# A change to a kernel

A Trainium2 kernel in raw Bass. Each change is traced through the code before it is run; then its result is given, and at the end why.

## The inputs

From the reference program:

~~~python
D_MODEL = 1024
BATCH = 1
SEQ = 256
DEPTH = 2
N_MIXERS = 2
N_HEADS = 16
HEAD_DIM = 64
NSA_KV_GROUPS = 4
NSA_Q_PER_GROUP = N_HEADS // NSA_KV_GROUPS
CMP_BLOCK = 32
CMP_STRIDE = 16
CMP_HIDDEN = 256
SEL_BLOCK = 64
SEL_TOPK = 16
SEL_Q_CHUNK = 64
WINDOW = 512
Q_BLOCK = 128
NUM_BUCKETS = 32
MAX_DISTANCE = 128
D_FF = 2816
RMS_EPS = 1e-6
NEG_INF = -1e30
FORCED_SCORE = 1e9
Q_DIM = N_HEADS * HEAD_DIM
KV_DIM = NSA_KV_GROUPS * HEAD_DIM
NSA_IN_DIM = Q_DIM + 6 * KV_DIM + 3 * N_HEADS
FOX_IN_DIM = 3 * Q_DIM + N_HEADS
N_NSA_LAYERS = (DEPTH + 1) // 2
N_FOX_LAYERS = DEPTH // 2
kernel_name = "nsa_fox_macaron_sandwich_hybrid"
_drawn_inputs = setup_inputs
def setup_inputs(seed: int = 0) -> dict:
    key = jax.random.key(seed)
    ks = jax.random.split(key, 16)
    nrm = lambda k, shape, fan_in: jax.random.normal(k, shape, jnp.float32) * (fan_in ** -0.5)
    dh = HEAD_DIM
    return {
        "x": jax.random.normal(ks[0], (BATCH, SEQ, D_MODEL), jnp.float32),
        "norm_g": 1.0 + 0.05 * jax.random.normal(ks[1], (DEPTH, 6, D_MODEL), jnp.float32),
        "ffn_w_gate": nrm(ks[2], (DEPTH, 2, D_MODEL, D_FF), D_MODEL),
        "ffn_w_up": nrm(ks[3], (DEPTH, 2, D_MODEL, D_FF), D_MODEL),
        "ffn_w_down": nrm(ks[4], (DEPTH, 2, D_FF, D_MODEL), D_FF),
        "rel_bias": 0.5 * jax.random.normal(ks[5], (NUM_BUCKETS, N_HEADS), jnp.float32),
        "nsa_w_in": nrm(ks[6], (N_NSA_LAYERS, D_MODEL, NSA_IN_DIM), D_MODEL),
        "nsa_cmp_pe": 0.1 * jax.random.normal(ks[7], (N_NSA_LAYERS, 2, CMP_BLOCK, dh), jnp.float32),
        "nsa_cmp_w1": nrm(ks[8], (N_NSA_LAYERS, 2, CMP_BLOCK * dh, CMP_HIDDEN), CMP_BLOCK * dh),
        "nsa_cmp_b1": 0.01 * jax.random.normal(ks[9], (N_NSA_LAYERS, 2, CMP_HIDDEN), jnp.float32),
        "nsa_cmp_w2": nrm(ks[10], (N_NSA_LAYERS, 2, CMP_HIDDEN, dh), CMP_HIDDEN),
        "nsa_w_out": nrm(ks[11], (N_NSA_LAYERS, Q_DIM, D_MODEL), Q_DIM),
        "fox_w_in": nrm(ks[12], (N_FOX_LAYERS, D_MODEL, FOX_IN_DIM), D_MODEL),
        "fox_b_f": 2.0 + 0.1 * jax.random.normal(ks[13], (N_FOX_LAYERS, N_HEADS), jnp.float32),
        "fox_w_out": nrm(ks[14], (N_FOX_LAYERS, Q_DIM, D_MODEL), Q_DIM),
    }
def setup_inputs(seed=0):
    import zlib
    import numpy as np
    out = dict(_drawn_inputs(seed))
    spreads = {}
    factors = {'nsa_cmp_b1': 6.62, 'fox_b_f': 30.544}
    for name, (base, spread) in spreads.items():
        noise = np.random.default_rng([zlib.crc32(name.encode()), seed]).standard_normal(out[name].shape)
        drawn = base * np.exp(spread * noise) if base else spread * noise
        out[name] = __import__('jax').numpy.asarray(drawn.astype(out[name].dtype))
    for name, factor in factors.items():
        out[name] = (out[name] * factor).astype(out[name].dtype)
    return out
~~~

## The kernel

This version passes the check below. Parts that the changes do not touch are left out, as marked.

~~~python
from contextlib import ExitStack
import numpy as np
import concourse.bass as bass
from concourse import mybir
F32 = mybir.dt.float32
F32R = mybir.dt.float32r
ALU = mybir.AluOpType
ACT = mybir.ActivationFunctionType
AX = mybir.AxisListType
P = 128
D = 1024
S = 256
KT = D // P
TT = S // P
FF = 2816
UC = 256
NCH = FF // UC
H = 16
DH = 64
G = 4
CB, CS = 32, 16
NC = (S - CB) // CS + 1
# ... lines 23 to 27 left out
RING = 4
# ... lines 29 to 31 left out
SCORES = S + P
KINDS = ["ffn", "nsa", "ffn", "ffn", "fox", "ffn"]
# ... lines 34 to 50 left out
C_ID, C_MASK, C_VALID, C_A1, C_A2, C_R, C_NEG, C_SEL = 0, 128, 384, 386, 402, 418, 420, 436
C_FOLD = C_SEL + P
C_END = C_FOLD + 64
# ... lines 54 to 81 left out
def trunk(nc, x, norm_g, w_gate, w_up, w_down, rel_bias, nsa_in, cmp_pe, cmp_w1, cmp_b1, cmp_w2,
          nsa_out, fox_in, fox_bf, fox_out, consts, onehots, out, scratch):
    with ExitStack() as ctx:
        def sb(name, shape, dt=F32):
            return ctx.enter_context(nc.sbuf_tensor(name, shape, dt))
        def sem(name):
            return ctx.enter_context(nc.semaphore(name))
# ... lines 89 to 104 left out
        normed = sb("normed", [P, TT, D])
# ... lines 106 to 109 left out
        kF = big[:, 0:2048].rearrange("p (k n) -> p k n", k=KT)
        vF = big[:, 2048:4096].rearrange("p (t n) -> p t n", t=TT)
        bias = sb("bias", [P, H, S])
        kcv = work[:, 0:1024].rearrange("p (r g t) -> p r g t", r=2, g=2)
        kN = sb("kN", [P, 2, 2, S])
        kX = sb("kX", [P, 2, 2, S])
        vN = sb("vN", [P, 2, TT, S])
        qT = sb("qT", [P, KT, S])
# ... lines 118 to 121 left out
        flat = sb("flat", [P, 1024])
# ... lines 123 to 136 left out
        cst = sb("cst", [P, C_END])
        tab = sb("tab", [NB + 1, H])
        small = sb("small", [36, P])
        smallT = sb("smallT", [P, 36])
        vec = sb("vec", [H, SCORES])
        gate_e = work[0:48, 1024:1024 + S]
        gateT = work[0:48, 1024 + S:1024 + 2 * S]
        hid_part = work[:, 1024:1024 + HID]
        gate = sb("gate", [P, TT, 48])
# ... lines 146 to 154 stand in the diff
        ms_half = sb("ms_half", [P, 4 * NSUB])
        ms = sb("ms", [P, 4 * NSUB])
        rstd = sb("rstd", [P, 4 * NSUB])
# ... lines 158 to 162 left out
        cmx = sb("cmx", [P, TT, H])
        csum = sb("csum", [P, TT, H])
        cfac = sb("cfac", [P, TT, H])
        ps = ctx.enter_context(nc.psum_tensor("ps", [P, 8, 512], F32))
        ident = cst[:, C_ID:C_ID + P]
        YB, GB, UB, OB, MB = 0, 4, 5, 6, 7
        CMB = YB + 3
        raw_in = [sem(f"raw_in{i}") for i in range(RING)]
        early_in = [sem(f"early_in{i}") for i in range(2)]
        w_hi, w_lo, unit_done = sem("w_hi"), sem("w_lo"), sem("unit_done")
        res_in = [sem("res0_in"), sem("res1_in")]
        ident_in, part_hi = sem("ident_in"), sem("part_hi")
        gate_cross, up_cross, gate_sum, up_sum = sem("gate_cross"), sem("up_cross"), sem("gate_sum"), sem("up_sum")
        cst_in, gw_in, small_in = sem("cst_in"), sem("gw_in"), sem("small_in")
        tab_in, oh_in, w2_in, bf_in = sem("tab_in"), sem("oh_in"), sem("w2_in"), sem("bf_in")
        gpre_in, gpost_in = sem("gpre_in"), sem("gpost_in")
        half_set = sem("half_set")
        sumsq, mean_ready, rstd_ready = sem("sumsq"), sem("mean_ready"), sem("rstd_ready")
        y_ready, yg_ready, res_ready, normed_ready = (
            sem("y_ready"), sem("yg_ready"), sem("res_ready"), sem("normed_ready"))
        y_half, cross_ready = sem("y_half"), sem("cross_ready")
        res_half, half_sumsq, half_mean = sem("res_half"), sem("half_sumsq"), sem("half_mean")
        xT_ready, xhi_ready, xlo_ready = sem("xT_ready"), sem("xhi_ready"), sem("xlo_ready")
        silu_ready, prod_ready, hhi_ready, hlo_ready = sem("silu_ready"), sem("prod_ready"), sem("hhi_ready"), sem("hlo_ready")
        prodT_mm = sem("prodT_mm")
        ghi_ready, glo_ready = sem("ghi_ready"), sem("glo_ready")
        pre_mm, pre_evac = sem("pre_mm"), sem("pre_evac")
        vec_out, bias_in = sem("vec_out"), sem("bias_in")
        proj_ready = sem("proj_ready")
        w1_in = [sem("w1k_in"), sem("w1v_in")]
        pairs_in = [sem("pairsk_in"), sem("pairsv_in")]
        kx_in = sem("kx_in")
        gates_mm, gate_exp, gate_step, gate_ready, gateT_mm = sem("gates_mm"), sem("gate_exp"), sem("gate_step"), sem("gate_ready"), sem("gateT_mm")
        kcmp_zero = sem("kcmp_zero")
        flat_ready, hid_mm, hid_ready, hidR_zero, hidR_ready = sem("flat_ready"), sem("hid_mm"), sem("hid_ready"), sem("hidR_zero"), sem("hidR_ready")
        cmp_mm, cmp_ready = sem("cmp_mm"), sem("cmp_ready")
        flat_pad, part_mm, part_ready = sem("flat_pad"), sem("part_mm"), sem("part_ready")
        sc_mm, sc_step, sc_logits, sc_exp = sem("sc_mm"), sem("sc_step"), sem("sc_logits"), sem("sc_exp")
        probc_zero, probc_ready, probcT_mm, probcT_ready = sem("probc_zero"), sem("probc_ready"), sem("probcT_mm"), sem("probcT_ready")
        scores_mm, logits_ready, exp_done = sem("scores_mm"), sem("logits_ready"), sem("exp_done")
# ... lines 203 to 210 stand in the diff
        PROJ0 = {"nsa": 0, "fox": 10}
        STAGES = {"nsa": H, "fox": H // 2}
        def norm_index(s, post, t):
# ... lines 214 to 222 left out
        def arrival_of(u):
            return early_in[EARLY[u]] if u in EARLY else raw_in[u % RING]
        def raw_of(u):
            if u in EARLY:
                return big[:, 2048 * EARLY[u]:2048 * EARLY[u] + 2048]
            return raw[:, u % RING, :]
        def bank_of(kind, k):
            if kind == "nsa":
                return (GB, UB)[k] if k < 2 else GB + 2 * (1 - k % 2)
            return GB + k if k < 4 else GB + 2 * (k % 2)
# ... lines 233 to 239 stand in the diff
            return normed[:, k % 2, 0:512].rearrange("p (a n) -> p a n", a=2)
        def wait_output(engine, s, t):
# ... lines 242 to 247 left out
        def _(sp):
            def load(u, a, src):
                if u in EARLY:
                    b = EARLY[u]
                    for n in range(2, NSUB):
                        if u == U0[n] + 1 + b:
                            if KINDS[n - 1] == "nsa":
                                sp.wait_ge(part_mm, 2)
                            elif KINDS[n - 1] == "fox":
                                sp.wait_ge(heads_mm if b else scores_mm, H + H // 2)
                            else:
                                sp.wait_ge(w_lo, U0[n - 1] + 2 + b)
                elif u >= RING:
                    sp.wait_ge(unit_done, u - RING + 1)
                sp.dma_start(raw_of(u).rearrange("p (a n) -> p a n", a=a), src).then_inc(arrival_of(u), 16)
# ... lines 263 to 266 left out
            def load_small():
# ... lines 268 to 274 left out
                for r in range(2):
                    sp.dma_start(gw[:, :, 48 + H * r:48 + H * r + H], fox_in[0][:, 3072:3088].rearrange("(k p) n -> p k n", p=P)).then_inc(gw_in, 16)
                    sp.dma_start(bf[H * r:H * r + H, :], fox_bf[0].rearrange("(h a) -> h a", a=1)).then_inc(bf_in, 16)
# ... lines 278 to 283 left out
            for s, kind in enumerate(KINDS):
                u0 = U0[s]
                if kind == "ffn":
# ... lines 287 to 293 left out
                    for c in range(1, NCH):
                        load_cols(gate_unit(u0, c), w_gate[i, m], c * UC)
                        load_cols(gate_unit(u0, c) + 1, w_up[i, m], c * UC)
                        if 2 <= c < NCH - 1:
                            load_rows(down_unit(u0, c - 2), w_down[i, m], (c - 2) * UC)
                    for c in range(NCH - 3, NCH):
# ... lines 300 to 306 stand in the diff
                        u = u0 + len(cols) + k
                        load_rows(u, wo, k * UC)
            for t in range(TT):
                for cols, signal in ((slice(0, 512), res_half), (slice(512, 1024), res_ready)):
                    sp.wait_ge(signal, TT * (NSUB - 1) + t + 1)
                    sp.dma_start(out[0, t * P:(t + 1) * P, cols], res[:, t, cols]).then_inc(stored, 16)
            sp.wait_ge(stored, 16 * 2 * TT)
        @block.gpsimd
        def _(pool):
            def rstd_of(s, post, t):
                scale = 4.0 if post and KINDS[s] == "ffn" else 1.0
                i = norm_index(s, post, t)
                eps = scale * EPS
                if post or s > 0:
                    pool.wait_ge(half_sumsq, i - 1)
                    nc.gpsimd.tensor_scalar(ms_half[:, i:i + 1], ss_half[:, i:i + 1], scale / D, eps, ALU.mult, ALU.add).then_inc(half_mean, 1)
# ... lines 323 to 325 left out
                nc.gpsimd.tensor_scalar(ms[:, i:i + 1], ss[:, i:i + 1], scale / D, eps, ALU.mult, ALU.add).then_inc(mean_ready, 1)
# ... lines 327 to 333 left out
            def load_gain(s, post):
                i, n = NORM[s]
                dst, signal = (g_post, gpost_in) if post else (g_pre, gpre_in)
# ... lines 337 to 363 left out
            def pair_tokens(kv):
                pool.wait_ge(proj_ready, kv + 3)
                if kv:
                    pool.wait_ge(flat_ready, 1)
                for a in range(2):
                    src = kcv[64 * a:64 * a + 64, kv, :, :]
                    pool.dma_start(pairsv[0:64, a:G:2, :], src).then_inc(pairs_in[kv], 16)
                    pool.dma_start(pairsv[64:128, a:G:2, 0:S - 1], src[:, :, 1:S]).then_inc(pairs_in[kv], 16)
# ... lines 372 to 375 left out
            for r in range(2):
                pool.wait_ge(proj_ready, 5 + r)
                for a in range(2):
                    pool.dma_start(kX[64 * (1 - a):64 * (1 - a) + 64, r, :, :], kN[64 * a:64 * a + 64, r, :, :]).then_inc(kx_in, 16)
# ... lines 380 to 385 left out
            for n in range(H):
                scale_probs(n)
            between_sublayers(1)
            for s in range(2, NSUB):
                load_gain(s, 1)
# ... lines 391 to 402 stand in the diff
        @block.scalar
        def _(act):
            def raw_here(u):
                act.wait_ge(arrival_of(u), arrivals(u))
                if u in EARLY:
                    act.wait_ge(unit_done, u - RING + 1)
            def hi(u):
                if u < NUNITS:
                    raw_here(u)
                    nc.scalar.activation(whi[:, u % RING, :], raw_of(u), ACT.Copy).then_inc(w_hi, 1)
            def hi_part(u, b):
                cols = slice(1024 * b, 1024 * b + 1024)
                if b == 0:
                    raw_here(u)
                nc.scalar.activation(whi[:, u % RING, cols], raw_of(u)[:, cols], ACT.Copy).then_inc(w_hi if b else part_hi, 1)
            def square(s, post, t, b):
                i = norm_index(s, post, t)
                cols = slice(512 * b, 512 * b + 512)
                if post:
                    src = ps[:, YB + 2 * t + b, :]
# ... lines 423 to 426 left out
                else:
                    src = res[:, t, cols]
# ... lines 429 to 438 left out
            def split_x(s, t):
                for b in range(2):
                    i = 4 * s + 2 * t + b
                    act.wait_ge(xT_ready, i + 1)
                    src = ps[:, YB + 2 * t + b, :].rearrange("p (k n) -> p k n", k=4)
# ... lines 444 to 453 left out
            def silu(f, u0, c):
                if c == 0:
# ... lines 456 to 458 left out
                    src = ps[:, GB, :]
                else:
                    act.wait_ge(gate_sum, (NCH - 1) * f + c)
                    src = silu_sb
                nc.scalar.activation(silu_sb, src, ACT.Silu).then_inc(silu_ready, 1)
            def hidden_hi(f, u0, c):
                if c == 0:
                    act.wait_ge(prodT_mm, f + 1)
                    src = ps[:, YB, :]
                else:
                    act.wait_ge(prod_ready, NCH * f + c + 1)
                    src = prod_sb
                if 2 <= c < NCH - 1:
                    act.wait_ge(unit_done, down_unit(u0, c - 2) + 1)
                dst = xhi[:, 0:2, :] if c == NCH - 1 else hhi[:, c % 2, :, :]
                nc.scalar.activation(dst, src.rearrange("p (a n) -> p a n", a=2), ACT.Copy).then_inc(hhi_ready, 1)
            def ffn(s):
# ... lines 476 to 494 left out
                for c in range(2, NCH - 1):
                    hidden_hi(f, u0, c - 1)
                    hi(down_unit(u0, c - 2))
                    columns(c)
                    hi(gate_unit(u0, c + 1) + 1)
                hidden_hi(f, u0, NCH - 2)
                hi(u0 + 30)
                columns(NCH - 1)
# ... lines 503 to 509 stand in the diff
                    b = n % PB
                    act.wait_ge(logits_ready, n + 1)
                    for a in range(2):
                        for t, (c0, c1) in enumerate(((0, P), (P, SCORES))):
                            p_ = prob[b][:, a, c0:c1]
                            last = nc.scalar.activation(p_, p_, ACT.Exp, bias=nmax[:, b, a, t:t + 1], scale=-1.0,
                                                        accum_out=ssum[:, b, a, t:t + 1])
                    last.then_inc(exp_done, 1)
                def heads_hi(k):
                    act.wait_ge(heads_mm, n0 + per * (k + 1))
                    nc.scalar.activation(xhi[:, k, :], ps[:, OB + k % 2, 0:S], ACT.Copy).then_inc(ohi_ready, 1)
                for i in range(N + LAG + 2):
                    if i >= LAG + 2 and (i - LAG - 1) % per == 0:
# ... lines 523 to 528 stand in the diff
            square_x(0)
            for b in range(2):
                hi_part(0, b)
            split_x(0, 0)
            square_x(1)
            hi(1)
            split_x(0, 1)
            for s, kind in enumerate(KINDS):
# ... lines 537 to 539 left out
                else:
                    nproj = 10 if kind == "nsa" else 12
                    def evacuate(k):
                        act.wait_ge(unit_done, u0 + k + 1)
                        bank = bank_of(kind, k)
                        if by_token(kind, k):
                            src = ps[:, bank, :].rearrange("p (a n) -> p a n", a=2)
                            dst = vN[:, k] if kind == "nsa" else vF[:, :, k * UC:(k + 1) * UC]
                            nc.scalar.activation(dst, src, ACT.Copy).then_inc(proj_ready, 1)
                        else:
                            act.wait_ge(proj_ready, PROJ0[kind] + k - 1)
                            scale = DH ** -0.5 if is_query(kind, k) else 1.0
                            nc.scalar.activation(cross_sb(k), cross_of(bank), ACT.Copy, scale=scale).then_inc(cross_ready, 1)
# ... lines 553 to 555 left out
                    def gelu(kv):
                        act.wait_ge(hid_mm, kv + 1)
                        for m in range(2):
                            last = nc.scalar.activation(hid[:, m, :], ps[:, CMB, HID + m * 64:HID + m * 64 + G * NC], ACT.Gelu_apprx_tanh,
# ... lines 560 to 566 stand in the diff
                        if kind == "nsa" and k == 3:
                            act.wait_ge(gates_mm, 1)
                            nc.scalar.activation(gate_e, ps[0:48, YB, 0:S], ACT.Exp, scale=-1.0).then_inc(gate_exp, 1)
# ... lines 570 to 572 left out
                            gelu(0)
                        if kind == "fox" and k == 3:
                            act.wait_ge(f_step, 2)
# ... lines 576 to 587 stand in the diff
                    square(s, 1, 0, b)
                if s + 1 == NSUB:
                    for b in range(2):
# ... lines 591 to 606 left out
        def _(dve):
            def lo(u):
                if u < NUNITS:
                    dve.wait_ge(w_hi, u + 1)
                    nc.vector.tensor_tensor(wlo[:, u % RING, :], raw_of(u), whi[:, u % RING, :].bitcast(F32), ALU.subtract).then_inc(w_lo, 1)
            def lo_part(u, b):
                cols = slice(1024 * b, 1024 * b + 1024)
# ... lines 614 to 620 left out
            def gain_output(s, t, b):
                i = norm_index(s, 1, t)
                cols = slice(512 * b, 512 * b + 512)
# ... lines 624 to 648 left out
            def split_x(s, t):
                for b in range(2):
                    dve.wait_ge(xhi_ready, 4 * s + 2 * t + b + 1)
                    src = ps[:, YB + 2 * t + b, :].rearrange("p (k n) -> p k n", k=4)
# ... lines 653 to 674 left out
            def hidden_lo(f, c):
                dve.wait_ge(hhi_ready, NCH * f + c + 1)
                src = prod_sb if c else ps[:, YB, :]
                hi_, lo_ = (xhi[:, 0:2, :], xlo[:, 0:2, :]) if c == NCH - 1 else (hhi[:, c % 2, :, :], hlo[:, c % 2, :, :])
                nc.vector.tensor_tensor(lo_, src.rearrange("p (a n) -> p a n", a=2), hi_.bitcast(F32), ALU.subtract).then_inc(hlo_ready, 1)
            def ffn(s):
# ... lines 681 to 695 left out
                if s == 0:
                    dve.wait_ge(ghi_ready, 1)
                    nc.vector.tensor_tensor(glo[:, :, :], gw, ghi[:, :, :].bitcast(F32), ALU.subtract).then_inc(glo_ready, 1)
                    dve.wait_ge(pre_mm, 1)
                    nc.vector.tensor_copy(smallT[:, :], ps[:, YB + 1, 0:36])
                    nc.vector.tensor_copy(vec[:, :], ps[0:H, YB + 1, 64:64 + SCORES]).then_inc(pre_evac, 1)
                for c in range(2, NCH - 1):
                    hidden_lo(f, c - 1)
                    lo(down_unit(u0, c - 2))
                    columns(c)
                    lo(gate_unit(u0, c + 1) + 1)
                hidden_lo(f, NCH - 2)
                lo(u0 + 30)
                columns(NCH - 1)
                hidden_lo(f, NCH - 1)
                lo(u0 + 32)
                lo(u0 + 33)
# ... lines 713 to 731 stand in the diff
                    last.then_inc(logits_ready, 1)
                def factors(n):
                    b = n % PB
                    dve.wait_ge(exp_done, n + 1)
                    if kind == "nsa":
                        nc.vector.reciprocal(rsum[:, b], ssum[:, b]).then_inc(rsum_ready, 1)
                        dve.wait_ge(rsum_ready, n + 1)
                        g0 = H * (1 + n % 2) + 2 * (n // 2)
                        g_ = gate[:, :, g0:g0 + 2].rearrange("p t a -> p a t")
                        nc.vector.tensor_tensor(fac[:, b], rsum[:, b], g_, ALU.mult).then_inc(fac_ready, 1)
                    else:
                        nc.vector.reciprocal(fac[:, b], ssum[:, b]).then_inc(fac_ready, 1)
                def probs_T(n):
# ... lines 745 to 748 left out
                    nc.vector.tensor_copy(probT[:, b], ps[:, GB:GB + 2, 0:SCORES]).then_inc(probT_ready, 1)
                def heads_lo(k):
                    dve.wait_ge(ohi_ready, p0 + k + 1)
                    nc.vector.tensor_tensor(xlo[:, k, :], ps[:, OB + k % 2, 0:S], xhi[:, k, :].bitcast(F32),
                                            ALU.subtract).then_inc(olo_ready, 1)
                for i in range(N + LAG + 2):
                    if i < N:
                        logits(n0 + i)
                    if i in after_logits:
                        after_logits[i]()
                    if i == N:
                        factors(n0 + i - 1)
                        lo(out_unit)
                    if i == N + 3:
                        lo(out_unit + 1)
                    if LAG <= i < N + LAG:
# ... lines 765 to 770 stand in the diff
            for b in range(2):
                lo_part(0, b)
            split_x(0, 0)
            norm_input(0, 1)
            lo(1)
            split_x(0, 1)
            for s, kind in enumerate(KINDS):
# ... lines 778 to 780 left out
                else:
                    nproj = 10 if kind == "nsa" else 12
                    def gather(kv):
# ... lines 784 to 786 left out
                        src = pairsv[:, :, :]
                        src = bass.AP(pairs[:, :].tensor, pairs[:, :].offset, [list(pairs[:, :].ap[0]), [2, 16], [S, G], [CS, NC]])
                        pe_ = smallT[:, 16 * kv:16 * kv + 16]
                        pe_ = bass.AP(pe_.tensor, pe_.offset, [list(pe_.ap[0]), [1, 16], [0, G], [0, NC]])
                        dst = flatv[:, :, 0:G * NC].rearrange("p k (g c) -> p k g c", g=G)
                        nc.vector.tensor_tensor(dst, src, pe_, ALU.add).then_inc(flat_ready, 1)
                    def join(k):
                        if by_token(kind, k):
                            return
                        dve.wait_ge(cross_ready, crossed(kind, k))
                        scale = DH ** -0.5 if is_query(kind, k) else 1.0
                        bank, c_ = bank_of(kind, k), cross_sb(k)
                        m_ = main_of(bank)
                        if kind == "nsa":
# ... lines 801 to 813 stand in the diff
                        if kind == "nsa":
                            if k == 4:
                                dve.wait_ge(gate_exp, 1)
                                nc.vector.tensor_scalar(gate_e, gate_e, 1.0, None, ALU.add).then_inc(gate_step, 1)
# ... lines 818 to 821 left out
                            if k == 6:
                                dve.wait_ge(gateT_mm, 1)
                                nc.vector.tensor_copy(gate[:, :, :], ps[:, YB, S:S + 96].rearrange("p (t n) -> p t n", t=TT)).then_inc(gate_ready, 1)
# ... lines 825 to 833 left out
                        elif k == 3:
                            dve.wait_ge(gates_mm, 2)
                            dve.wait_ge(bf_in, 32)
                            nc.vector.tensor_scalar(fT[:, 0, :], ps[0:32, YB, 0:S], bf[:, :], None, ALU.add).then_inc(f_step, 1)
                            dve.wait_ge(f_step, 1)
                            nc.vector.scalar_tensor_tensor(fT[:, 1, :], fT[:, 0, :], -1.0, fT[:, 0, :], ALU.mult, ALU.max).then_inc(f_step, 1)
                        elif k == 4:
                            dve.wait_ge(f_ln, 1)
                            nc.vector.scalar_tensor_tensor(fT[:, 1, :], fT[:, 0, :], 0.0, fT[:, 3, :], ALU.min, ALU.subtract).then_inc(f_step, 1)
# ... lines 843 to 862 stand in the diff
                            src = hid[:, m, :]
                            src = bass.AP(src.tensor, src.offset, [list(src.ap[0]), [NC, G], [0, 4], [1, NC]])
                            last = nc.vector.tensor_copy(hidR[:, m, :, :, 0:NC], src)
# ... lines 866 to 870 left out
                        s_ = ps[:, OB, 0:TT * H * NC].rearrange("p (t h c) -> p t h c", t=TT, c=NC)
                        nc.vector.tensor_tensor(sc[:, 0, :, 0:c1], s_[:, 0, :, 0:c1], bias_at(slice(None), P + CB - 1, c1, CS), ALU.add)
                        nc.vector.tensor_scalar(sc[:, 0, :, c1:NC], s_[:, 0, :, c1:NC], NEG, None, ALU.add)
                        nc.vector.tensor_tensor(sc[:, 1, :, :], s_[:, 1], bias_at(slice(None), CB - 1, NC, CS), ALU.add).then_inc(sc_step, 1)
# ... lines 875 to 879 left out
                        nc.vector.tensor_tensor(s3, s3, spread(cmx), ALU.subtract).then_inc(sc_logits, 1)
                    def compressed_probs():
                        dve.wait_ge(sc_exp, 1)
                        nc.vector.tensor_reduce(csum[:, :, :].rearrange("p t h -> p (t h)"), s3, AX.X, ALU.add).then_inc(sc_step, 1)
# ... lines 884 to 886 left out
                        for t in range(TT):
                            last = nc.vector.scalar_tensor_tensor(cfac[:, t, :], cfac[:, t, :], cst[:, C_VALID + t:C_VALID + t + 1],
                                                                  gate[:, t, 0:H], ALU.mult, ALU.mult)
# ... lines 890 to 892 left out
                        nc.vector.tensor_tensor(probc.rearrange("p t h c -> p (t h) c")[:, :, 0:NC], s3, spread(cfac), ALU.mult).then_inc(probc_ready, 1)
                    def compressed_values():
                        dve.wait_ge(cmp_mm, 2)
                        nc.vector.tensor_copy(vcmp[:, :, :], ps[:, MB, 0:256].rearrange("p (g d) -> p g d", g=G)).then_inc(cmp_ready, 1)
                    def compressed_transposed():
                        for t in range(TT):
# ... lines 899 to 905 stand in the diff
                    gain_output(s, 0, b)
                add_output(s, 0)
# ... lines 908 to 922 left out
        def _(pe):
            def mm(out_, l, r, start, stop):
                return nc.tensor.matmul(out_, l, r, start=start, stop=stop)
# ... lines 926 to 944 left out
            def tokens(u, slot, bank, tiles=(0, 1), x_parts=None, before={}):
                pe.wait_ge(w_lo, u + 1)
                wh, wl = wcols(slot)
                for t in tiles:
                    for k in range(KT):
                        if k in before:
                            before[k]()
                        if x_parts is not None and k in (0, 4):
                            pe.wait_ge(xlo_ready, x_parts + 1 + k // 4)
                        last = split_mm(ps[:, bank, t * UC:(t + 1) * UC], (xhi[:, k, t * P:(t + 1) * P], xlo[:, k, t * P:(t + 1) * P]),
                                        (wh[:, k, :], wl[:, k, :]), k == 0, k == KT - 1)
                if TT - 1 in tiles:
                    last.then_inc(unit_done, 1)
            def twin_features(u, bank, between=None):
                pe.wait_ge(w_lo, u + 1)
                wh, wl = wcols(u % RING)
                for a in range(2):
                    if a == 1 and between:
                        between()
                    cols = slice(a * P, (a + 1) * P)
                    for k in range(KT):
                        mm(ps[:, bank + a, 0:2 * S], wh[:, k, cols], xhl[:, k, :, :].rearrange("p b n -> p (b n)"), k == 0, False)
                    for k in range(KT):
                        last = mm(ps[:, bank + a, 0:S], wl[:, k, cols], xhi[:, k, :], False, k == KT - 1)
                last.then_inc(unit_done, 1)
            def twin_tile(u, bank, t, before={}):
# ... lines 971 to 975 left out
                for part in range(2):
                    if part and t == 0:
                        pe.wait_ge(w_lo, u + 1)
                    for a in range(2):
                        cols = slice(a * P, (a + 1) * P)
                        o_ = ps[:, bank + a, :].rearrange("p (b n) -> p b n", b=2)[:, :, tile]
# ... lines 982 to 991 left out
            def tokens_tile(u, bank, t, before={}):
                wh, wl = wcols(u % RING)
                tile = slice(t * P, (t + 1) * P)
                o_ = ps[:, bank, t * UC:(t + 1) * UC]
# ... lines 996 to 1020 left out
            def last_rows(u, left, t, between=None):
                wh, wl = wrows(u % RING)
                tile = slice(t * P, (t + 1) * P)
                for b in range(2):
                    cols = slice(512 * b, 512 * b + 512)
                    o_ = ps[:, YB + 2 * t + b, :]
# ... lines 1027 to 1078 left out
                third = tokens_tile if KINDS[s] == "fox" else twin_tile
# ... lines 1080 to 1150 left out
            def compress_out(kv):
                if kv == 0:
                    pe.wait_ge(w2_in, 48)
                    pe.wait_ge(hid_ready, 1)
                    for m in range(2):
                        last = mm(ps[:, CMB, 384:384 + G * NC], w2k[:, m, :, :].rearrange("p r d -> p (r d)"), hid[:, m, :], m == 0, m == 1)
                else:
                    pe.wait_ge(hidR_ready, 1)
                    for g in range(G):
                        for m in range(2):
                            last = mm(ps[:, MB, g * DH:(g + 1) * DH], hidR[:, m, g, :, :].rearrange("p r c -> p (r c)"),
                                      w2v[:, m, :], m == 0, m == 1)
                last.then_inc(cmp_mm, 1)
            def attend(kind, after_scores, out_rows, out_opening, projected):
                n0, p0, N = STAGE0[kind], PAIR0[kind], STAGES[kind]
                per = 2 if kind == "nsa" else 1
                def side(h):
                    return slice(64 * (h % 2), 64 * (h % 2) + 64)
                def keys(n, a):
                    if kind == "nsa":
                        h, g = 2 * (n // 2) + a, n // G
# ... lines 1172 to 1178 stand in the diff
                    h = 2 * (n - n0) + a
                    return vF[:, t, h * DH:(h + 1) * DH]
                def scores(n):
                    b = n % 2
                    if kind == "nsa" and n == 1:
                        pe.wait_ge(hid_ready, 2)
                    if n >= 2:
                        pe.wait_ge(logits_ready, n - 1)
# ... lines 1187 to 1194 stand in the diff
                    b = n % PB
                    pe.wait_ge(prob_ready, n + 1)
                    if n >= 1:
# ... lines 1198 to 1224 left out
                for i in range(N + LAG + 1):
# ... lines 1226 to 1231 left out
                    if i == N + 1:
                        pe.wait_ge(logits_ready, n0 + N)
# ... lines 1234 to 1236 left out
                    if i == N + LAG:
                        out_opening()
                    if i >= LAG + 1:
                        heads(n0 + i - LAG - 1)
            pe.wait_ge(ident_in, 16)
            for s, kind in enumerate(KINDS):
                u0 = U0[s]
                if kind == "ffn":
                    ffn(s)
                    continue
# ... lines 1247 to 1259 stand in the diff
                        pe.wait_ge(gate_ready, 1)
                        for t in range(TT):
                            last = nc.tensor.transpose(ps[:, YB, S + 48 * t:S + 48 * (t + 1)], gateT[:, t * P:(t + 1) * P], cst[0:48, C_ID:C_ID + 48])
# ... lines 1263 to 1266 left out
                        compress_fold((k - 6) // 3)
                    if kind == "nsa" and k == 7:
# ... lines 1269 to 1279 stand in the diff
                        pe.wait_ge(gate_ready, 2)
                        pe.wait_ge(cmp_ready, 1)
                        for t in range(TT):
                            for pair in range(H // 2):
                                c0 = (t * H + 2 * pair) * NC
                                last = mm(ps[:, OB, c0:c0 + 2 * NC], qT[:, pair, t * P:(t + 1) * P], kcmp[:, 2 * pair // G, :, :], True, True)
                        last.then_inc(sc_mm, 1)
                    def compressed_T():
                        pe.wait_ge(probc_ready, 1)
                        pe.wait_ge(cmp_ready, 2)
                        for t in range(TT):
                            for g in range(G):
# ... lines 1292 to 1300 stand in the diff
                    pe.wait_ge(olo_ready, PAIR0[kind] + 2 * k + 2)
                    rows(u0 + nproj + k, (u0 + nproj + k) % RING, heads_of(k), k == 0)
# ... lines 1303 to 1309 stand in the diff
_INS = ["x", "norm_g", "ffn_w_gate", "ffn_w_up", "ffn_w_down", "rel_bias", "nsa_w_in", "nsa_cmp_pe",
        "nsa_cmp_w1", "nsa_cmp_b1", "nsa_cmp_w2", "nsa_w_out", "fox_w_in", "fox_b_f", "fox_w_out"]
# ... lines 1312 to 1322 left out
    args.append(nc.dram_tensor("scratch", (H, SCORES), F32, kind="Internal").ap())
# ... lines 1324 to 1326 left out
~~~

## The check

Each version is built for the chip and then run in the instruction-level simulator with its race detector on. The run must end, and the outputs must be finite and agree with the reference within bounds. A version can fail by a data race, a semaphore race, a deadlock, NaN or inf, wrong values, a read of memory that it has not written, or a refusal by the build. The simulator fills memory that was never written with NaN and refuses most reads of bytes that still belong to an earlier tile.

## Change 1, to the kernel above

~~~diff
--- before.py
+++ after.py
@@ -146,9 +146,7 @@
         fT = pairs[0:32, :].rearrange("p (k t) -> p k t", k=4)
         cum = flat[0:32, 0:S]
         zeros = flat[0:32, S:2 * S]
-        cum_wide = flat[:, 2 * S:3 * S]
-        qF = [qT, bias[:, 0:KT, :]]
-        kFs = [kF, bias[:, KT:2 * KT, :]]
+        near = [v[:, :, :, :].rearrange("p r g (x n) -> p (r g x) n", n=P) for v in (kN, kX)]
         bf = sb("bf", [32, 1])
         ss = sb("ss", [P, 4 * NSUB])
         ss_half = sb("ss_half", [P, 4 * NSUB])
@@ -203,8 +201,8 @@
         rsum_ready, fac_ready, prob_ready = sem("rsum_ready"), sem("fac_ready"), sem("prob_ready")
         probT_mm, probT_ready, heads_mm = sem("probT_mm"), sem("probT_ready"), sem("heads_mm")
         ohi_ready, olo_ready = sem("ohi_ready"), sem("olo_ready")
-        f_step, f_exp, f_ln, cum_ready, cum_mm, wide_ready, decay_ready = (
-            sem("f_step"), sem("f_exp"), sem("f_ln"), sem("cum_ready"), sem("cum_mm"), sem("wide_ready"), sem("decay_ready"))
+        f_step, f_exp, f_ln, cum_ready, cum_out, decay_in, decay_ready = (
+            sem("f_step"), sem("f_exp"), sem("f_ln"), sem("cum_ready"), sem("cum_out"), sem("decay_in"), sem("decay_ready"))
         stored = sem("stored")
         STAGE0 = {"nsa": 0, "fox": H}
         PAIR0 = {"nsa": 0, "fox": 8}
@@ -233,7 +231,7 @@
         def by_token(kind, k):
             return k < (2 if kind == "nsa" else 4)
         def is_query(kind, k):
-            return k >= 6 if kind == "nsa" else 4 <= k < 8
+            return k >= 6 if kind == "nsa" else k >= 4 and k % 2 == 0
         def crossed(kind, k):
             return k - 1 if kind == "nsa" else 8 + k - 3
         def cross_sb(k):
@@ -300,7 +298,7 @@
                         load_rows(down_unit(u0, c), w_down[i, m], c * UC)
                 else:
                     w, wo = (nsa_in[0], nsa_out[0]) if kind == "nsa" else (fox_in[0], fox_out[0])
-                    cols = [1792, 2304, 1024, 1280, 1536, 2048, 0, 256, 512, 768] if kind == "nsa" else [UC * k for k in (8, 9, 10, 11, 0, 1, 2, 3, 4, 5, 6, 7)]
+                    cols = [1792, 2304, 1024, 1280, 1536, 2048, 0, 256, 512, 768] if kind == "nsa" else [UC * k for k in (8, 9, 10, 11, 0, 4, 1, 5, 2, 6, 3, 7)]
                     for k, c0 in enumerate(cols):
                         load_cols(u0 + k, w, c0)
                     for k in range(4):
@@ -391,12 +389,10 @@
                 if s + 1 < NSUB:
                     load_gain(s + 1, 0)
                 if KINDS[s] == "fox":
-                    pool.wait_ge(wide_ready, 1)
-                    for h in range(H):
-                        o_ = slice(64 * (1 - h % 2), 64 * (1 - h % 2) + 64)
-                        last = nc.gpsimd.tensor_scalar(qF[h % 2][o_, h // 2, :], cum_wide[o_, :], cst[o_, C_A1 + h:C_A1 + h + 1],
-                                                       cst[o_, C_A2 + h:C_A2 + h + 1], ALU.mult, ALU.add)
-                    last.then_inc(decay_ready, 1)
+                    pool.wait_ge(cum_ready, 1)
+                    pool.dma_start(scratch[:, 0:S], cum[0:H, :]).then_inc(cum_out, 16)
+                    pool.wait_ge(cum_out, 16)
+                    pool.dma_start(bias[:, :, :], bass.AP(scratch.tensor, 0, [[0, P], [SCORES, H], [1, S]])).then_inc(decay_in, 16)
                     for n in range(H, H + H // 2):
                         scale_probs(n)
                 between_sublayers(s)
@@ -503,7 +499,7 @@
                 hi(u0 + 32)
                 hidden_hi(f, u0, NCH - 1)
                 hi(u0 + 33)
-            def attend(kind, out_unit):
+            def attend(kind, out_unit, after_exps):
                 n0, p0, N = STAGE0[kind], PAIR0[kind], STAGES[kind]
                 per = 2 if kind == "nsa" else 1
                 def exps(n):
@@ -523,6 +519,8 @@
                         heads_hi((i - LAG - 1) // per - 1)
                     if i < N:
                         exps(n0 + i)
+                    if i in after_exps:
+                        after_exps[i]()
                     if i in (N, N + 2):
                         hi(out_unit + (i - N) // 2)
             act.dma_start(ident, consts[:, C_ID:C_ID + P]).then_inc(ident_in, 16)
@@ -560,7 +558,7 @@
                                                         bias=smallT[:, 32 + 2 * kv + m:33 + 2 * kv + m])
                         last.then_inc(hid_ready, 1)
                     hi(u0 + 3)
-                    for k in range(1, nproj):
+                    for k in range(1, nproj if kind == "nsa" else nproj - 1):
                         evacuate(k - 1)
                         if k > 1:
                             hi(u0 + k + 2)
@@ -576,12 +574,15 @@
                             nc.scalar.activation(fT[:, 2, :], fT[:, 1, :], ACT.Exp, scale=-1.0).then_inc(f_exp, 1)
                             act.wait_ge(f_exp, 1)
                             nc.scalar.activation(fT[:, 3, :], fT[:, 2, :], ACT.Ln, bias=1.0).then_inc(f_ln, 1)
-                    evacuate(nproj - 1)
+                    def next_to_last():
+                        evacuate(nproj - 2)
+                        hi(u0 + nproj + 1)
                     if kind == "nsa":
+                        evacuate(nproj - 1)
                         gelu(1)
                         act.wait_ge(sc_logits, 1)
                         nc.scalar.activation(sc[:, :, :, :], sc[:, :, :, :], ACT.Exp).then_inc(sc_exp, 1)
-                    attend(kind, u0 + nproj + 2)
+                    attend(kind, u0 + nproj + 2, {} if kind == "nsa" else {0: next_to_last, 1: lambda: evacuate(nproj - 1)})
                     for k in range(2, 3):
                         hi(u0 + nproj + k + 2)
                 for b in range(2):
@@ -713,19 +714,26 @@
             def bias_at(h, j0, count, step):
                 v = bias[:, h, S - 1 - j0:S - j0]
                 return bass.AP(v.tensor, v.offset, [list(d) for d in v.ap[:-1]] + [[-step, count]])
-            def attend(kind, out_unit, after_logits):
+            def attend(kind, out_unit, after_logits, after_factors):
                 n0, p0, N = STAGE0[kind], PAIR0[kind], STAGES[kind]
                 per = 2 if kind == "nsa" else 1
-                mask = cst[:, C_MASK:C_MASK + S]
                 def logits(n):
                     b = n % PB
                     dve.wait_ge(scores_mm, n + 1)
+                    if n == H:
+                        dve.wait_ge(decay_ready, 3)
+                    if kind == "fox" and n - n0 in (2, 3):
+                        dve.wait_ge(proj_ready, PROJ0[kind] + 9 + n - n0)
                     if n >= PB:
                         dve.wait_ge(probT_mm, n - PB + 1)
                     for a in range(2):
                         for t, (c0, c1) in enumerate(((0, P), (P, SCORES))):
                             j0 = P if t == 0 else 0
-                            add = bias_at(2 * (n // 2) + a, j0, S - j0, 1) if kind == "nsa" else mask[:, j0:S]
+                            if kind == "nsa":
+                                add = bias_at(2 * (n // 2) + a, j0, S - j0, 1)
+                            else:
+                                h = 2 * (n - n0) + a
+                                add = bias[:, h, :] if t else near[h // 8][:, h % 8, :]
                             last = nc.vector.tensor_tensor_reduce(
                                 out=prob[b][:, a, c0:c1], in0=ps[:, 2 * (n % 2) + a, c0:c1], in1=add, scale=-1.0, scalar=3e38,
                                 op0=ALU.add, op1=ALU.min, accum_out=nmax[:, b, a, t:t + 1])
@@ -765,6 +773,8 @@
                         probs_T(n0 + i - LAG)
                     if 1 <= i < N:
                         factors(n0 + i - 1)
+                    if i in after_factors:
+                        after_factors[i]()
                     if i >= LAG + 2 and (i - LAG - 1) % per == 0:
                         heads_lo((i - LAG - 1) // per - 1)
             norm_input(0, 0)
@@ -801,13 +811,11 @@
                             dst = qT[:, 2 * (k - 6):2 * (k - 6) + 2, :] if k >= 6 else [kcv[:, 0], kcv[:, 1], kN[:, 0], kN[:, 1]][k - 2]
                             nc.vector.scalar_tensor_tensor(dst, m_, scale, c_, ALU.mult, ALU.add).then_inc(proj_ready, 1)
                         else:
-                            halves, c = (qF, 2 * (k - 4)) if k < 8 else (kFs, 2 * (k - 8))
-                            for r in range(2):
-                                o_ = slice(64 * r, 64 * r + 64)
-                                last = nc.vector.scalar_tensor_tensor(halves[r][o_, c:c + 2, :], m_[o_], scale, c_[o_], ALU.mult, ALU.add)
-                            last.then_inc(proj_ready, 1)
+                            c = 2 * ((k - 4) // 2)
+                            dst = (kF if k % 2 else qT)[:, c:c + 2, :]
+                            nc.vector.scalar_tensor_tensor(dst, m_, scale, c_, ALU.mult, ALU.add).then_inc(proj_ready, 1)
                     lo(u0 + 3)
-                    for k in range(1, nproj):
+                    for k in range(1, nproj if kind == "nsa" else nproj - 1):
                         join(k - 1)
                         if k > 1:
                             lo(u0 + k + 2)
@@ -843,20 +851,18 @@
                             dve.wait_ge(f_step, 3)
                             nc.vector.memset(zeros, 0.0).then_inc(f_step, 1)
                             dve.wait_ge(f_step, 4)
-                            nc.vector.tensor_tensor_scan(cum[:, :], zeros, fT[:, 1, :], 0.0, ALU.add, ALU.add).then_inc(cum_ready, 1)
-                        elif k == 6:
-                            dve.wait_ge(cum_mm, 1)
-                            nc.vector.tensor_copy(cum_wide, ps[:, YB + 1, 0:S]).then_inc(wide_ready, 1)
-                        elif k == 7:
-                            dve.wait_ge(wide_ready, 1)
-                            for r in range(2):
-                                o_ = slice(64 * (1 - r), 64 * (1 - r) + 64)
-                                v = cum_wide[o_, :]
-                                v = bass.AP(v.tensor, v.offset, [list(v.ap[0]), [0, KT], [1, S]])
-                                nc.vector.tensor_scalar(kFs[r][o_, :, :], v, cst[o_, C_R:C_R + 1], cst[o_, C_R + 1:C_R + 2],
-                                                        ALU.mult, ALU.add).then_inc(f_step, 1)
-                    join(nproj - 1)
+                            nc.vector.tensor_tensor_scan(cum[:, :], zeros, fT[:, 1, :], 0.0, ALU.add, ALU.subtract).then_inc(cum_ready, 1)
+                        elif k in (9, 10):
+                            dve.wait_ge(decay_in, 16)
+                            m_ = cst[:, C_MASK + P:C_MASK + S]
+                            for dst, src in [(near[r], bias[:, 8 * r:8 * r + 8, 0:P]) for r in range(2)] if k == 9 else [(bias[:, :, P:S], bias[:, :, P:S])]:
+                                m_h = bass.AP(m_.tensor, m_.offset, [list(m_.ap[0]), [0, src.shape[1]], [1, P]])
+                                nc.vector.tensor_tensor(dst, src, m_h, ALU.add).then_inc(decay_ready, 1)
+                    def next_to_last():
+                        join(nproj - 2)
+                        lo(u0 + nproj + 1)
                     if kind == "nsa":
+                        join(nproj - 1)
                         dve.wait_ge(hid_ready, 2)
                         dve.wait_ge(hidR_zero, 1)
                         for m in range(2):
@@ -899,7 +905,8 @@
                             dve.wait_ge(probcT_mm, t + 1)
                             nc.vector.tensor_copy(probcT[:, :, t * P:(t + 1) * P],
                                                   ps[:, MB - t, :].rearrange("p (g n) -> p g n", g=G)).then_inc(probcT_ready, 1)
-                    attend(kind, u0 + nproj + 2, {0: compressed_probs, 1: compressed_values, 2: compressed_transposed} if kind == "nsa" else {})
+                    attend(kind, u0 + nproj + 2, {0: compressed_probs, 1: compressed_values, 2: compressed_transposed} if kind == "nsa" else {0: next_to_last},
+                           {} if kind == "nsa" else {1: lambda: join(nproj - 1)})
                     for k in range(2, 3):
                         lo(u0 + nproj + k + 2)
                 for b in range(2):
@@ -1172,7 +1179,7 @@
                         k_ = kN if a == g % 2 else kX
                         return h, k_[side(a), n % 2, g // 2, :]
                     h = 2 * (n - n0) + a
-                    return h, kFs[a][:, h // 2, :]
+                    return h, kF[side(a), h // 2, :]
                 def values(n, a, t):
                     if kind == "nsa":
                         return vN[:, n % 2, t, (n // G) * DH:(n // G + 1) * DH]
@@ -1187,8 +1194,10 @@
                     for t, (c0, c1) in enumerate(((0, P), (P, SCORES))):
                         for a in range(2):
                             h, k_ = keys(n, a)
+                            if kind == "fox" and t == a == 0:
+                                pe.wait_ge(proj_ready, PROJ0[kind] + 6 + 2 * (h // 4))
                             o_ = ps[:, 2 * b + a, c0:c1]
-                            q_ = qT[side(h), h // 2, :] if kind == "nsa" else qF[a][:, h // 2, :]
+                            q_ = qT[side(h), h // 2, :]
                             last = mm(o_, q_[:, t * P:(t + 1) * P], k_[:, 0:c1 - c0], True, True)
                     last.then_inc(scores_mm, 1)
                 def probs_T(n):
@@ -1247,13 +1256,15 @@
                 open_sublayer(s)
                 pr0 = PROJ0[kind]
                 nproj = 10 if kind == "nsa" else 12
-                for k in range(2, nproj):
+                def project(k):
+                    pe.wait_ge(proj_ready, pr0 + k - 1)
+                    if by_token(kind, k):
+                        tokens(u0 + k, (u0 + k) % RING, bank_of(kind, k))
+                    else:
+                        twin_features(u0 + k, bank_of(kind, k))
+                for k in range(2, nproj if kind == "nsa" else nproj - 2):
                     if k >= 3:
-                        pe.wait_ge(proj_ready, pr0 + k - 1)
-                        if by_token(kind, k):
-                            tokens(u0 + k, (u0 + k) % RING, bank_of(kind, k))
-                        else:
-                            twin_features(u0 + k, bank_of(kind, k))
+                        project(k)
                     if kind == "nsa" and k == 2:
                         gates(YB, 0, 48)
                     if kind == "nsa" and k == 5:
@@ -1269,11 +1280,8 @@
                         compress_out(0)
                     if kind == "fox" and k == 2:
                         gates(YB, 48, GWC)
-                    if kind == "fox" and k == 5:
-                        pe.wait_ge(cum_ready, 1)
-                        mm(ps[:, YB + 1, 0:S], cst[0:2 * H, C_SEL:C_SEL + P], cum[:, :], True, True).then_inc(cum_mm, 1)
-                pe.wait_ge(proj_ready, pr0 + nproj - 1)
                 if kind == "nsa":
+                    pe.wait_ge(proj_ready, pr0 + nproj - 1)
                     pe.wait_ge(kx_in, 64)
                     def compressed_scores():
                         pe.wait_ge(proj_ready, pr0 + nproj)
@@ -1292,9 +1300,6 @@
                                 last = nc.tensor.transpose(ps[:, MB - t, g * P:(g + 1) * P],
                                                            probc[:, t, G * g:G * g + G, :].rearrange("p h c -> p (h c)"), ident)
                             last.then_inc(probcT_mm, 1)
-                else:
-                    pe.wait_ge(decay_ready, 1)
-                    pe.wait_ge(f_step, 6)
                 def heads_of(k):
                     return lambda j: (xhi[:, 2 * k + j, :], xlo[:, 2 * k + j, :])
                 def out_rows(k):
@@ -1303,7 +1308,8 @@
                 def out_opening():
                     pe.wait_ge(olo_ready, PAIR0[kind] + 4)
                     rows_tile(u0 + nproj + 1, heads_of(1), 0)
-                attend(kind, {0: compressed_scores, 1: lambda: compress_out(1), 2: compressed_T} if kind == "nsa" else {}, out_rows, out_opening,
+                attend(kind, {0: compressed_scores, 1: lambda: compress_out(1), 2: compressed_T} if kind == "nsa" else
+                       {0: lambda: project(10), 1: lambda: project(11)}, out_rows, out_opening,
                        (proj_ready, pr0 + nproj))
                 close_sublayer(u0 + nproj + 1, [heads_of(k) for k in range(1, 4)],
                                lambda i: pe.wait_ge(olo_ready, PAIR0[kind] + 2 * i + 4), next_T(s), 1)
~~~

### Trace

1. Hunks in order.
- Views: `cum_wide`, `qF`, `kFs` go; `near` views `kN` and `kX` as [P, 8, 128].
- Semaphores: `cum_mm`, `wide_ready` go; `cum_out`, `decay_in` come.
- `is_query` for fox: even k from 4.
- SP: fox column order becomes 8,9,10,11,0,4,1,5,2,6,3,7.
- Pool: decay rows replaced by two DMAs, `cum` to `scratch`, `scratch` broadcast to `bias`.
- ACT: projection loop stops at k=10; `evacuate(10)` with `hi(u0+13)`, and `evacuate(11)`, run inside `attend`.
- DVE: `logits` adds `near` or `bias`, with new waits; `join` writes `qT`/`kF`; scan subtracts; mask adds at k=9,10; joins 10 and 11 inside `attend`.
- PE: fox keys use 64 rows; `project(10)` and `project(11)` follow scores stages 0 and 1; the `cum` matmul and the waits on `decay_ready`, `f_step` 6 and `proj_ready` go.

2. Are the columns paired with the right destination? k=4 loads 0 (Q0), k=5 loads 1024 (K0), k=6 Q1, k=7 K1, k=10 Q3, k=11 K3. `c = 2 * ((k - 4) // 2)` gives 0,0,2,2,4,4,6,6. Even k is the query in `is_query`, and odd k goes to `kF`, so the scale matches too. Both destinations are [P, 2, S]. `kF[side(a), h // 2, :]` and `qT[side(h), h // 2, :]` share partitions because h is 2(n-n0)+a. The two sides write banks 2b and 2b+1, so different row tiles do not share a bank.

3. Is the decay sign right? `fT[:, 1]` is min(x,0) - ln(1+exp(-|x|)), the log of the sigmoid. The scan computes (0 + state) - logf, hence -c_j. The wanted logit is qk + c_i - c_j. The c_i term is constant over a row and cancels in softmax. `accum_out` takes the row extreme after the addition, so the exponent stays bounded.

4. Does the mask survive the split? Formerly t=0 used mask columns P:S and t=1 columns 0:S. With the second tile's queries, the first 128 keys are all visible, so only P:S holds the triangle. `near[r]` receives `bias[:, 8r:8r+8, 0:P]` plus that triangle; afterwards `bias[:, :, P:S]` gets it in place. `near[h // 8][:, h % 8, :]` selects h=0 as r0 index 0, h=8 as r1 index 0, h=15 as r1 index 7. Each is [P,128] against 128 PSUM columns; `bias[:, h, :]` is 256 against 256. The k=9 reads and the k=10 writes cover disjoint columns.

5. Who fills `bias`? Pool waits `cum_ready`, sends `cum[0:H, :]` to `scratch`, waits `cum_out` 16, and only then reads `scratch`. The Trainium skill's DMA page says the full completion increment is the order between dependent DMAs; it is present. Row stride SCORES matches both accesses. DVE waits `decay_in` 16. The old readers of `bias` are NSA logits on DVE, before the scan, so `cum_ready` covers them. The gate rows 0 to 15 of `cum` come from the first copy loaded at 48.

6. Are `kN` and `kX` free at k=9? Their PE readers are NSA scores. DVE waited `scores_mm` through stage 15 in NSA attention. The DMAs filling `kX` were covered by PE's `kx_in` 64 before those scores. `decay_ready` reaches 2 at k=9 and 3 at k=10, and `logits(16)` waits 3. The fox loop is range(1, 11), so k=10 runs. These buffers' unseen uses in the omitted lines cannot be checked.

7. Can PE start scores too early? n=16, h=0 waits 10+6=16: joins 0 to 5 complete. n=18, h=4 waits 18: through K1. n=20 waits 20: through k=9. n=22, h=12 waits 22: all. n=17 needs the same blocks as n=16. Every block is covered.

8. Does the interleaving lock up? PE: scores(16), project(10), scores(17), project(11). project(10) waits 19, join 8, and `w_lo` u0+11, produced by DVE in its k=8 trip. project(11) waits 20, join 9, done in the k=10 trip, and `w_lo` u0+12 from k=9. ACT: exps(16) waits logits(16), then evacuate(10) waits `unit_done` u0+11. DVE: logits(16), join(10), lo(u0+13), logits(17), factors(16), join(11). factors(16) needs exps(16), which ACT issues first. exps(17) needs logits(17), ahead of factors(16). evacuate(11) follows and needs project(11), which depends on neither. No cycle appears.

9. Weight slots: hi(u0+13) overwrites the slot of u0+9, and evacuate(10) has waited for `unit_done` u0+11. The next call is hi(u0+14) at i=N=8, so the order of `w_hi` stays sequential.

10. PSUM: project(10) uses banks 4,5 and project(11) banks 6,7. probs_T also writes 4,5. It waits `prob_ready`, which needs factors(16), issued on DVE after join(10), itself after evacuate(10). heads write 6,7. The DVE branch `i == N + 3` must be reachable in range(N+LAG+2) for lo(out_unit+1) to run, so LAG is at least 2; DVE's probs_T(16) therefore follows join(11) at i=1. That closes 6,7 even apart from `projected`. Scores use 0 to 3, and the third scores waits `logits_ready` 17.

11. Where does PE wait on `projected`, value 22? The line is left out. Placed before project(11) it would hang. The NSA hook `compressed_scores` has its own wait for all projections at i=0, which fits a later placement, at the first transposes. No printed line shows a hang.

12. Could a cross buffer meet a prob buffer? `cross_sb(10)` is `normed[:, 0, 0:512]` and `cross_sb(11)` is `normed[:, 1, 0:512]`. The new wait in `logits` for stages 2 and 3 is 21 and 22, exactly joins 10 and 11. That fits prob buffers 2 and 3 in `normed`, though their definition is left out. evacuate(11) waits 20, so join(9) has finished with that half.

13. Does a head write overwrite projection inputs? `heads_hi` writes `xhi` only after `heads_mm`, which PE raises after project(11); matmuls complete in program order by the skill's TensorE page. `kF` is now written at join(5) rather than join(8), over the raw of unit u0+1; lo(u0+1) and its `w_hi` are far behind, and PE waited `w_lo` for that unit before the `unit_done` that leads to the `cross_ready` of join(5). Reloading that half waits `scores_mm` 24.

14. Weighing: arithmetic, counts and banks agree. The riskiest new access is the late cross copy into `normed` beside the live prob buffers, closed by `dve.wait_ge(proj_ready, PROJ0[kind] + 9 + n - n0)`. What remains is the unseen placement of `projected` and of the prob buffers. The forecast is that the version passes.

Verdict before the run: it passes the check (chance of passing: 82 in 100).

### Result

The version passed the check. It also gave the right result on a Trainium2 chip.

## Why change 1 passed

A near version failed with a data race:

~~~text
RaceCondition: Single-core race (core 0)
WRITE(normed) without proper synchronization with prior op READ(normed) which is DVE instruction #584, but this WRITE is only synchronized with DVE instructions through #582.
Prior Instruction I-2982 : DVE TensorScalarPtr wait:S[cross_ready]>=16 out=[dt.float32@big_set+1536:[[4096, 128], [1, 512]]] in=[dt.float32@ps_set+3072:[[4096, 128], [512, 2], [1, 256]], 1, dt.float32@normed_set+1024:[[2048, 128], [1, 512]]] op0=AluOpType.mult reverse0=False op1=AluOpType.add reverse1=False apply_transpose=False is_tensor_scalar_addr=False is_scalar_tensor_tensor=True is_tensor_tensor_scan=False negate_second_output=False  update:S[proj_ready]++1
[cut]
~~~

From that version to this one:

~~~diff
--- before.py
+++ after.py
@@ -723,4 +723,6 @@
                     if n == H:
                         dve.wait_ge(decay_ready, 3)
+                    if kind == "fox" and n - n0 in (2, 3):
+                        dve.wait_ge(proj_ready, PROJ0[kind] + 9 + n - n0)
                     if n >= PB:
                         dve.wait_ge(probT_mm, n - PB + 1)
~~~

The change moves `join(10)` and `join(11)` inside `attend`, so they read `cross_sb(10)` and `cross_sb(11)`, the first 512 columns of each of the two halves of `normed`, while fox attention is already filling its prob buffers. `dve.wait_ge(proj_ready, PROJ0[kind] + 9 + n - n0)` keeps this right. With `PROJ0["fox"]` = 10, stage 2 waits for 21, the increment of `join(10)`, and stage 3 for 22, the increment of `join(11)`.

The near version lacks just these lines. Its message names the prior read I-2982. It waits `cross_ready` >= 16, which is `8 + k - 3` for k = 11. It reads `normed` from element 1024 for 512 elements, reads PSUM from element 3072 (bank 6), writes `big` from 1536 (`kF[:, 6:8, :]`) and increments `proj_ready`. That is `join(11)`, DVE #584.

The later write is known to be ordered only through #582. The printed part of the message does not name it; likely it is the `tensor_tensor_reduce` of stage 3 into `prob[3]`, whose definition is left out. The message shows that issue order on one engine does not order this write after the read; a semaphore wait or an explicit drain must cover it. The skill pages measure stale reads after same-engine writes, and not this read-then-write order, so harm on a chip is not shown.

The trace in hindsight. The forecast was right. Step 12 decided it: it named the late cross copies beside the prob buffers and computed 21 and 22 for joins 10 and 11. The near run confirms the hazard for join 11; its message says nothing of join 10. One detail of step 13 is false: `join(8)` was not the first write to `kF` before the change, because the old `k == 7` branch already wrote `kFs[0][64:128]`, which is `kF`. Its conclusion stands, since `join(5)` waits `cross_ready`, which follows through `unit_done` from PE's wait on `w_lo` for unit u0+1. Step 12 inferred the prob buffers' place from the wait, since their definition is left out; the message shows that a later write does meet the half `join(11)` reads. Step 11 left open where PE waits for `projected`, and the pass settles that it causes no hang. Step 8's PE order and step 6's further uses of `kN` and `kX` also rested on left-out lines; the checker found no fault there. Step 5 did not ask whether the earlier DMA reads of `scratch` had ended before the new write; the pass shows no race reported.

To carry over. When work that reads a scratch region is moved into a loop that reuses the region for other buffers, find the first later write to each half and the semaphore wait that covers the last read, even when both are on the Vector engine.
